# A change to a kernel

A Trainium2 kernel in Tile. Each change is traced through the code before it is run; then its result is given, and at the end why.

## The inputs

From the reference program:

~~~python
D_MODEL = 1024
BATCH = 1
SEQ = 256
DEPTH = 2
HEAD_DIM = 64
D_MIX = D_MODEL
RWKV_HEADS = (3 * D_MIX) // (8 * HEAD_DIM)
D_RWKV = RWKV_HEADS * HEAD_DIM
ATTN_HEADS = (3 * D_MIX) // (8 * HEAD_DIM)
D_ATTN = ATTN_HEADS * HEAD_DIM
D_CONV = D_MIX - D_RWKV - D_ATTN
DECAY_LORA = 32
ICLR_LORA = 32
GATE_LORA = 64
CONV_WIDTH = 31
DILATED_PATTERNS = ((128, 1), (512, 4), (2048, 16))
ATTN_BLOCK = 128
D_FF = 2816
NORM_EPS = 1e-6
RWKV_GN_EPS = 64e-5
CONV_LN_EPS = 1e-5
D_SHIFT = 3 * D_RWKV + DECAY_LORA + ICLR_LORA + GATE_LORA
D_IN = D_SHIFT + 3 * D_ATTN + 2 * D_CONV
DEPTH_2 = 1
D_MIX_2 = D_MODEL
ATTN_WIDTH = D_MIX_2 // 2
CONV_WIDTH_2 = D_MIX_2 // 4
POOL_WIDTH = D_MIX_2 - ATTN_WIDTH - CONV_WIDTH_2
N_ATTN_HEADS = ATTN_WIDTH // HEAD_DIM
POOL_WINDOWS = (2, 4, 8, 16)
N_POOL_GROUPS = len(POOL_WINDOWS)
POOL_GROUP = POOL_WIDTH // N_POOL_GROUPS
CONV_K = 3
MOBA_BLOCK = 256
MOBA_TOP_K = 3
NUM_BUCKETS = 32
MAX_DISTANCE = 1024
LN_EPS = 1e-5
NEG_INF = -1e30
def setup_inputs(seed=0):
    out = dict(first_inputs(seed))
    for name, value in second_inputs(seed + 1).items():
        if name != "x":
            out[name + "_2"] = value
    return out
def setup_inputs(seed=0):
    import zlib
    import numpy as np
    out = dict(_drawn_inputs(seed))
    spreads = {}
    factors = {'rwkv_w2': 4.036,
     'rwkv_k_k': 3.358,
     'rwkv_ln_b': 7.518,
     'attn_q_norm': 5.203,
     'attn_k_norm': 5.025,
     'conv_dw_b': 3.351,
     'conv_ln_b': 7.426,
     'ln1_g_2': 2.835}
    for name, (base, spread) in spreads.items():
        noise = np.random.default_rng([zlib.crc32(name.encode()), seed]).standard_normal(out[name].shape)
        drawn = base * np.exp(spread * noise) if base else spread * noise
        out[name] = __import__('jax').numpy.asarray(drawn.astype(out[name].dtype))
    for name, factor in factors.items():
        out[name] = (out[name] * factor).astype(out[name].dtype)
    return out
~~~

## The kernel

This version passes the check below. Parts that the changes do not touch are left out, as marked.

~~~python
import math
from contextlib import ExitStack
import numpy as np
import concourse.bass as bass
import concourse.tile as tile
from concourse import mybir
from concourse._compat import with_exitstack
F32 = mybir.dt.float32
F32R = mybir.dt.float32r
I32 = mybir.dt.int32
AF = mybir.ActivationFunctionType
OP = mybir.AluOpType
T, DM, ND = 256, 1024, 8
DFF, NF = 2816, 22
NL = 2
H6, H8 = 6, 8
TAPS = 31
FIRST = 2 * 3 * ND + 128
TAIL, AHEAD = 3, 5
XG = 6
OUT = 2
WO = (3, 4, 5, 6, 7, 0, 1, 2)
KO = (0, 2, 4, 6, 1, 3, 5, 7)
EXPH = math.exp(-0.5)
ALPHA = 2.0 ** 0.25
NEG = -1e30
class Pack:
    def __init__(self):
        self.parts, self.at, self.n = [], {}, 0
    def add(self, name, a):
        a = np.asarray(a, np.float32)
        a = a.reshape(a.shape[0], -1)
        if a.shape[0] < 128:
            a = np.concatenate([a, np.zeros((128 - a.shape[0], a.shape[1]), np.float32)])
        self.parts.append(a)
        self.at[name] = (self.n, a.shape[1])
        self.n += a.shape[1]
    def array(self):
        return np.ascontiguousarray(np.concatenate(self.parts, 1))
def _pt(v):
    return v.reshape(-1, 128).T
def _ffn_pack(g, u, d):
    out = np.empty((NF, 128, 3, 1024), np.float32)
    out[:, :, 0] = g.reshape(8, 128, NF, 128).transpose(2, 1, 0, 3).reshape(NF, 128, 1024)
    out[:, :, 1] = u.reshape(8, 128, NF, 128).transpose(2, 1, 0, 3).reshape(NF, 128, 1024)
    out[:, :, 2] = d.reshape(NF, 128, 1024)
    return out.reshape(NF * 128, 3072)
def _cols(w, c0, n):
    return w[:, c0:c0 + n].reshape(-1, 128, n).transpose(1, 0, 2).reshape(128, -1)
# ... lines 50 to 52 left out
def _bucket(n):
    large = 16 + (np.log(np.maximum(n, 1).astype(np.float32) / np.float32(16)) / np.float32(math.log(64.0))
                  * np.float32(16)).astype(np.int32)
    return np.where(n < 16, n, np.minimum(large, 31))
def _alibi(n):
    def pow2(m):
        start = 2.0 ** (-8.0 / m)
        return [start ** (i + 1) for i in range(m)]
    c = 2 ** int(math.floor(math.log2(n)))
    return pow2(c) + pow2(2 * c)[0::2][: n - c]
def _shape_constants():
    p = np.arange(128)
    j = np.arange(128)
    C = {}
# ... lines 67 to 77 left out
    mult = (d >= 0) * ((d <= 128) * 1 + (d % 4 == 0) * 1 + (d % 16 == 0) * 1)
# ... lines 79 to 83 left out
    M = np.zeros((4, 256, 256))
# ... lines 85 to 89 left out
def host_arrays(I):
    I = {n: np.asarray(a) for n, a in I.items()}
    A = {"x": np.ascontiguousarray(I["x"][0].reshape(T, ND, 128).transpose(2, 1, 0)).reshape(128, -1)}
    P = Pack()
    L = [Pack() for l in range(NL)]
    for l in range(NL):
        g = lambda n: I[n][l]
        for n in (1, 2):
            A[f"ffn{n}_{l}"] = _ffn_pack(*[g(f"ffn{n}_w_{s}") for s in ("gate", "up", "down")])
        w = g("w_in")
        A[f"win_{l}"] = np.concatenate([_cols(w, c * 128, 128) for c in ORDER1] + [_cols(w, 2048, 384)], 1)
# ... lines 101 to 111 left out
        L[l].add("qn", np.tile(g("attn_q_norm")[:, None], (2, 1)))
        L[l].add("kn", np.tile(g("attn_k_norm")[:, None], (2, 1)))
# ... lines 114 to 133 left out
    A["pack"] = P.array()
    return A, (P.at, L[0].at)
@with_exitstack
def tile_model(ctx, tc, A, at, out):
    nc = tc.nc
    act, dve, pe, pool = nc.scalar, nc.vector, nc.tensor, nc.gpsimd
    cst = ctx.enter_context(tc.tile_pool(name="cst", bufs=1))
    wts = ctx.enter_context(tc.tile_pool(name="wts", bufs=1))
    xs = ctx.enter_context(tc.tile_pool(name="xs", bufs=1))
    tmp = ctx.enter_context(tc.tile_pool(name="tmp", bufs=1))
    psum = ctx.enter_context(tc.tile_pool(name="psum", bufs=1, space=bass.MemoryType.PSUM))
    dram = ctx.enter_context(tc.tile_pool(name="dram", bufs=1, space=bass.MemoryType.DRAM))
    NB = {"mm": 3, "rk": 2, "at": 3}
    def bank(tag="mm", dt=F32):
        return psum.tile([128, 512], F32, name=tag, bufs=NB[tag])
    NT = {"t1": 7, "r1": 4, "a1": 2, "m2": 2}
    def t1(name="t1", dt=F32, tag="t1"):
        return tmp.tile([128, T], dt, name=name, tag=tag, bufs=NT[tag])
    def r1(name):
        return t1(name, tag="r1")
    def a1(name):
        return t1(name, tag="a1")
    NH = {"rh": 5, "ah": 4}
    def half(name, n=1, tag="rh"):
        t = tmp.tile([128, 384], F32, name=name, tag=tag, bufs=NH[tag])
        return t if n == 1 else t.rearrange("p (n j) -> p n j", n=n)
    N3 = {"t3": 8, "u3": 5, "c3": 5}
    def t3(name, tag="t3", dt=F32):
        return tmp.tile([128, 774 if tag == "t3" else 768], dt, name=name, tag=tag, bufs=N3[tag])
    def u3(name, dt=F32):
        return t3(name, "u3", dt)
    def c3(name):
        return t3(name, "c3")
    def raws():
        return tmp.tile([128, 516], F32, name="raws", bufs=2)
    def tiny(name, tag, n):
        return tmp.tile([128, 24], F32, name=name, tag=tag, bufs=4)[:, :n]
    def ar(name):
        return tmp.tile([128, 1536], F32, name=name, tag="ar", bufs=1)
    def v3(t, n=256):
        return t[:, :3 * n].rearrange("p (f t) -> p f t", f=3)
    pk = cst.tile([128, A["pack"].shape[1]], F32, name="pk")
    nc.sync.dma_start(pk[:, :FIRST], A["pack"][:, :FIRST])
    x = xs.tile([128, ND, T], F32, name="x")
    warm = cst.tile([128, 1], F32, name="warm")
    pool.memset(warm, 0.0)
    act.activation(warm, warm, AF.Silu)
    ones = cst.tile([128, 128], F32, name="ones")
    dve.memset(ones, 1.0)
    eps = {}
    for v in (1e-6, 1e-12, 64e-5, 1e-5):
        e = cst.tile([128, 1], F32, name="eps%d" % len(eps))
        dve.memset(e, v)
        eps[v] = e
    def par(name, i=0, n=1, p0=0, p1=128):
        o, w = at[0][name]
        return pk[p0:p1, o + i:o + i + n]
    def par3(name, a, p0=0, p1=128):
        o, w = at[0][name]
        return pk[p0:p1, o:o + w].rearrange("p (a b) -> p a b", a=a)
    ident = par("ident", 0, 128)
    hsel = par("hsel", 0, 2)
    smask = par3("smask", 4)
    m0, m1 = par("m0"), par("m1")
    mhalf = cst.tile([128, 1], F32, name="mhalf")
    pool.memset(mhalf, -0.5)
    def piece(src, r0, c0, n=1024, centre=False):
        raw = wts.tile([128, 1024], F32, name="raw", bufs=3)
        nc.sync.dma_start(raw[:, :n], src[r0:r0 + 128, c0:c0 + n])
        hi = wts.tile([128, 1024], F32R, name="hi", bufs=6)
        lo = wts.tile([128, 1024], F32R, name="lo", bufs=5)
        if centre:
            m = tmp.tile([128, 2], F32, name="wmean", bufs=3)
            act.activation(raw[:, :n], raw[:, :n], AF.Copy, accum_out=m[:, 0:1])
            act.activation(m[:, 1:2], m[:, 0:1], AF.Copy, scale=-1.0 / n)
            act.activation(hi[:, :n], raw[:, :n], AF.Identity, bias=m[:, 1:2])
            dve.scalar_tensor_tensor(lo[:, :n], raw[:, :n], m[:, 1:2], hi[:, :n].bitcast(F32), op0=OP.add, op1=OP.subtract)
        else:
            act.activation(hi[:, :n], raw[:, :n], AF.Copy)
            dve.tensor_sub(lo[:, :n], raw[:, :n], hi[:, :n].bitcast(F32))
        return hi, lo
    def mm(out, lhsT, rhs, start=True, stop=True):
        pe.matmul(out, lhsT, rhs, start=start, stop=stop, skip_group_check=True)
    def mm3(out, ah, al, bh, bl, start, stop):
        mm(out, ah, bh, start, False)
        mm(out, ah, bl, False, False)
        mm(out, al, bh, False, stop)
    def rsqrt(v, n, tag, eng):
        y, h, t = tiny("ny", tag, n), tiny("nh", tag, n), tiny("nt", tag, n)
        dve.tensor_scalar(y.bitcast(I32), v.bitcast(I32), -0.5, float(0x5F3759DF), op0=OP.mult, op1=OP.add)
        eng.tensor_scalar(h, v, -0.5, None, op0=OP.mult)
        for _ in range(3):
            eng.tensor_tensor(t, y, y, op=OP.mult)
            eng.tensor_tensor(t, t, h, op=OP.mult)
            if eng is dve:
                dve.scalar_tensor_tensor(y, t, 1.5, y, op0=OP.add, op1=OP.mult)
            else:
                pool.tensor_scalar(t, t, 1.5, None, op0=OP.add)
                pool.tensor_tensor(y, y, t, op=OP.mult)
        return y
    def token_rsqrt(ps, n, scale, eps_, tag, eng=pool):
        v = tiny("nv", tag, n)
        act.activation(v, ps, AF.Identity, scale=scale, bias=eps[eps_])
        return rsqrt(v, n, tag, eng)
    def spread(ps, r):
        for c in range(2):
            mm(ps[:, c * 128:c * 128 + 128], r[:, c:c + 1].to_broadcast([128, 128]), ident, c == 0)
    def head_rsqrt(sqs, scale, eps_, b, rb, tag, eng):
        n = 2 * len(sqs)
        for f, sq in enumerate(sqs):
            for c in range(2):
                mm(b[:, c * n + 2 * f:c * n + 2 * f + 2], sq[:, c * 128:c * 128 + 128], hsel, c == 0 and f == 0)
        r = token_rsqrt(b[:, :2 * n], 2 * n, scale, eps_, tag, eng)
        act.activation(rb.rearrange("p c (h i) -> p (c h) i", i=64), r[:, :, None].to_broadcast([128, 2 * n, 64]), AF.Copy)
    def head_spread(ps, rb, f, start=True):
        for c in range(2):
            mm(ps[:, c * 128:c * 128 + 128], rb[:, c, f * 128:f * 128 + 128], ident, start and c == 0)
    def hilo():
        return (xs.tile([128, T], F32R, name="xh", bufs=10), xs.tile([128, T], F32R, name="xl", bufs=11))
    def colsB(ps, w, hl, start):
        hi, lo = w
        for k in KO:
            s = slice(k * 128, k * 128 + 128)
            mm3(ps, hi[:, s], lo[:, s], *hl[k], start=start and k == KO[0], stop=k == KO[-1])
    def colsA(ps, ws, n, hl, half):
        kp = 1024 // n
        s = slice(half * 128, half * 128 + 128)
        for k in range(ND):
            hi, lo = ws[k // kp]
            c = slice((k % kp) * n, (k % kp) * n + n)
            xh, xl = hl[k]
            mm(ps, xh[:, s], hi[:, c], k == 0, False)
            mm(ps, xl[:, s], hi[:, c], False, False)
            mm(ps, xh[:, s], lo[:, c], False, k == ND - 1)
    early = []
    for d in range(0, ND, 2):
        nc.sync.dma_start(x[:, d:d + 2], A["x"][:, d * T:(d + 2) * T].rearrange("p (d t) -> p d t", d=2))
        if d == XG:
            early.append(piece(A["ffn1_0"], 0, 0))
    class Norm:
        def __init__(self, gname):
            self.g, self.hl, self.st = gname, {}, None
        def tile(self, d):
            if not self.hl:
                self.st = bank("at")
            xh, xl = hilo()
            act.activation(xh, x[:, d], AF.Identity, scale=par(self.g, d))
            dve.scalar_tensor_tensor(xl, x[:, d], par(self.g, d), xh.bitcast(F32), op0=OP.mult, op1=OP.subtract)
            sq = t1("sq")
            first = self.g == "norm_ffn10"
            if first and d % 2:
                pool.tensor_tensor(sq, x[:, d], x[:, d], op=OP.mult)
            else:
                act.activation(sq, x[:, d], AF.Square)
            if first and self.hl:
                dve.tensor_tensor(sq, sq, self.sq, op=OP.add)
            if not first or d == ND - 1:
                for c in range(2):
                    mm(self.st[:, c:c + 1], sq[:, c * 128:c * 128 + 128], ones[:, 0:1],
                       (first or not self.hl) and c == 0, len(self.hl) == ND - 1)
            self.sq = sq
            self.hl[d] = (xh, xl)
        def end(self):
            if self.g == "norm_ffn10":
                v, self.r = tiny("lv", "nn", 2), tiny("lr", "nn", 2)
                act.activation(v, self.st[:, :2], AF.Identity, scale=1.0 / DM, bias=eps[1e-6])
                pool.tensor_tensor(self.r, v, mhalf.to_broadcast([128, 2]), op=OP.pow)
            else:
                self.r = token_rsqrt(self.st[:, :2], 2, 1.0 / DM, 1e-6, "nn", dve)
            R = xs.tile([128, T], F32, name="R", bufs=1)
            b = bank("at")
            spread(b[:, :T], self.r)
            act.activation(R, b[:, :T], AF.Copy)
            return R
    def accs(tags=("mm", "mm", "at", "at")):
        return [bank(t).rearrange("p (j t) -> p j t", j=2) for t in tags]
    def split(src, scale=None, to=None):
        hi, lo = to or hilo()
        if scale is None:
            act.activation(hi, src, AF.Copy)
            dve.tensor_sub(lo, src, hi.bitcast(F32))
        else:
            act.activation(hi, src, AF.Identity, scale=scale)
            dve.scalar_tensor_tensor(lo, src, scale, hi.bitcast(F32), op0=OP.mult, op1=OP.subtract)
        return hi, lo
    def ends(parts, finish):
        for i, d in enumerate(KO):
            for e in KO[:AHEAD] if i == 0 else KO[i + AHEAD - 1:i + AHEAD]:
                for p in parts[:-1]:
                    p(e)
            parts[-1](d)
            finish(d)
    def ffn(src, hl, gate, finish, centre=False, tail=TAIL, early=()):
        acc = accs()
        wait = []
        early = list(early)
        fresh = bool(early)
        def down(d, i, wd, hh, hlo):
            s = slice(d * 128, d * 128 + 128)
            mm3(acc[d // 2][:, d % 2], wd[0][:, s], wd[1][:, s], hh, hlo,
                start=(i == 0 and d % 2 == 0), stop=(i == NF - 1))
        for i in range(NF):
            wg, wu, wd = [early.pop() if early else piece(src, i * 128, c * 1024, centre=centre and c == 2) for c in range(3)]
            b = bank("rk").rearrange("p (j t) -> p j t", j=2)
            ks = range(ND) if fresh else KO
            for k, j, w in [(k, j, w) for k in ks for j, w in ((0, wg), (1, wu))] if not fresh else [(k, j, w) for j, w in ((0, wg), (1, wu)) for k in ks]:
                s = slice(k * 128, k * 128 + 128)
                mm3(b[:, j], w[0][:, s], w[1][:, s], *hl[k], start=(k == ks[0] and j == 0), stop=(k == ks[-1]))
            fresh = False
            h = gate(i, b)
            hh = t1("hh", F32R)
            act.activation(hh, h, AF.Copy)
            hlo = t1("hl", F32R)
            dve.tensor_sub(hlo, h, hh.bitcast(F32))
            if wait and i <= NF - tail:
                for d in range(ND):
                    down(d, *wait[0])
                wait.pop()
            wait.append((i, wd, hh, hlo))
        ends([lambda d, w=w: down(d, *w) for w in wait], lambda d: finish(d, acc[d // 2][:, d % 2]))
    def swiglu(R):
        def gate(i, b):
            gu = t3("gu")[:, :512].rearrange("p (j t) -> p j t", j=2)
            dve.tensor_tensor(gu, b, R[:, None, :].to_broadcast([128, 2, T]), op=OP.mult)
            s = t1("s")
            act.activation(s, gu[:, 0], AF.Silu)
            h = t1("h")
            dve.tensor_tensor(h, gu[:, 1], s, op=OP.mult)
            return h
        return gate
    def residual(scale, nxt):
        def finish(d, ps):
            dve.scalar_tensor_tensor(x[:, d], ps, scale, x[:, d], op0=OP.mult, op1=OP.add)
            if nxt is not None:
                nxt.tile(d)
        return finish
    def attend(h, q, k, vtok, bias_of, scale, o=None):
        f, p = h // 2, slice((h % 2) * 64, (h % 2) * 64 + 64)
        bias = tmp.tile([128, T], F32, name="bias", bufs=2)
        nc.sync.dma_start(bias, bias_of[:, h * T:h * T + T])
        ps = bank("at")
        mm(ps[:, 0:128], q(f)[p, 0:128], k(f)[p, 0:128], True)
        mm(ps[:, 128:384], q(f)[p, 128:256], k(f)[p, 0:256], False)
        P = half("P", tag="ah")
        mx = tmp.tile([128, 4], F32, name="mx", bufs=2)
        for i, (c0, c1) in enumerate(((0, 128), (128, 384))):
            dve.tensor_tensor_reduce(P[:, c0:c1], ps[:, c0:c1], bias[:, 256 - (c1 - c0):256], -scale, 3e38,
                                     OP.add, OP.min, mx[:, i:i + 1])
            act.activation(P[:, c0:c1], P[:, c0:c1], AF.Exp, scale=-1.0, bias=mx[:, i:i + 1],
                           accum_out=mx[:, 2 + i:3 + i])
        rc = tmp.tile([128, 2], F32, name="rc", bufs=2)
        dve.reciprocal(rc, mx[:, 2:4])
        dg = a1("dg").rearrange("p (i j) -> p i j", i=2)
        for i in range(2):
            act.activation(dg[:, i], ident, AF.Identity, scale=rc[:, i:i + 1])
        pt = bank("at")
        for j in range(3):
            mm(pt[:, j * 128:j * 128 + 128], P[:, j * 128:j * 128 + 128], dg[:, min(j, 1)], j == 0)
        PT = half("PT", tag="ah")
        act.activation(PT, pt[:, :384], AF.Copy)
        if h % 2 == 0:
            o = bank("at")
        c = slice(h * 64, h * 64 + 64)
        mm(o[p, 0:256], vtok[0][:, c], PT[:, 0:256], True, False)
        mm(o[p, 128:256], vtok[1][:, c], PT[:, 256:384], False, True)
        return o if h % 2 == 0 else split(o[:, :T])
    def relative_bias():
        b = bank("at")
        oh = t1("oh")
        nc.sync.dma_start(oh[:32], A["onehot"])
        mm(b[:8, :T], par("relb", 0, 8, 0, 32), oh[:32])
        eb = half("eb")[:8]
        pool.memset(eb[:, T:], NEG)
        act.activation(eb[:, :T], b[:8, :T], AF.Copy, scale=8.0)
        ebd = dram.tile([8, 384], F32, name="ebd")
# ... lines 409 to 412 left out
        res = dram.tile([128, 8 * T], F32, name="rel")
# ... lines 414 to 423 left out
    def mixers(l, hl, R, rtok):
        W = A[f"win_{l}"]
        lpk = tmp.tile([128, A["pack_0"].shape[1]], F32, name="lpk", bufs=1)
        nc.sync.dma_start(lpk, A[f"pack_{l}"])
        def lpar(name, i=0, n=1, p0=0, p1=128):
            o, w = at[1][name]
            return lpk[p0:p1, o + i:o + i + n]
# ... lines 431 to 433 left out
        omu = tmp.tile([128, 10], F32, name="omu", bufs=2)
# ... lines 435 to 440 left out
                b = bank("rk" if len(tiles) == 1 else "mm")
# ... lines 442 to 450 left out
        mix = [None] * 8
# ... lines 452 to 464 left out
        z = tmp.tile([128, 572], F32, name="z", bufs=1).rearrange("p (j t) -> p j t", j=2)
        pool.memset(z[:, :, 0:30], 0.0)
        def zcols(j):
            b = bank()
            colsB(b[:, 0:T], piece(W, 0, col[19 + j]), hl, True)
            colsB(b[:, T:2 * T], piece(W, 0, col[21 + j]), hl, False)
            gu = raws()[:, :512].rearrange("p (j t) -> p j t", j=2)
            dve.tensor_tensor(gu, b.rearrange("p (j t) -> p j t", j=2), R[:, None, :].to_broadcast([128, 2, T]), op=OP.mult)
            th = t1("th", tag="m2")
            act.activation(th, gu[:, 1], AF.Tanh, scale=0.5)
            dve.scalar_tensor_tensor(z[:, j, 30:], th, 1.0, gu[:, 0], op0=OP.add, op1=OP.mult)
        ca = {}
        def taps(j, k0, k1):
            if k0 == 0:
                ca[j] = tmp.tile([128, T], F32, name="ca", bufs=2)
                act.activation(ca[j], z[:, j, 30:], AF.Identity, scale=lpar("taps", j * TAPS + 30))
            for k in range(k0, min(k1, 30)):
                dve.scalar_tensor_tensor(ca[j], z[:, j, k:k + T], lpar("taps", j * TAPS + k), ca[j], op0=OP.mult, op1=OP.add)
            if k1 > 30:
                act.activation(ca[j], ca[j], AF.Identity, scale=0.5, bias=lpar("conv_dw_b", j))
# ... lines 485 to 498 left out
        E_ = t3("E"); E = E_.rearrange("p (f c t) -> p f c t", f=3, c=2)
# ... lines 500 to 507 left out
        D = tmp.tile([128, 3], F32, name="D", bufs=2)
# ... lines 509 to 511 left out
        ha = tmp.tile([128, 9], F32, name="ha", bufs=2)
# ... lines 513 to 536 left out
        AR = ar("AR").rearrange("p (f c j t) -> p f c j t", f=3, c=2, j=2)
# ... lines 538 to 543 left out
        n6 = lambda t: t[:, :768].rearrange("p (n j) -> p n j", n=6)
        def scores(c, lh, j, mk, dst, tag="rk"):
            for hh in range(2):
                b = bank(tag)[:, :384].rearrange("p (n t) -> p n t", n=3)
                for i, (h, f, p, hc) in enumerate(heads[hh::2]):
                    mm(b[:, i], lh[p, f, c], AR[p, f, c, j], i == 0)
                dve.tensor_tensor(dst[:, hh::2], b, smask[:, mk, None, :].to_broadcast([128, 3, 128]), op=OP.mult)
        def zeroed(name):
            return n6(u3(name))
# ... lines 553 to 559 left out
        gq = tmp.tile([128, 1], F32, name="gq", bufs=2)
        dve.scalar_tensor_tensor(gq, lpar("qn"), 0.125, lpar("kn"), op0=OP.mult, op1=OP.mult)
        def qkcols(name, base):
            t = c3(name)
            for j0, m in ((0, 2), (2, 1)):
                b = bank()
                for j in range(m):
                    colsB(b[:, j * T:j * T + T], piece(W, 0, col[base + j0 + j]), hl, j == 0)
                act.activation(t[:, j0 * T:(j0 + m) * T], b[:, :m * T], AF.Copy)
            return t
        def qknorm(t, gain):
# ... lines 571 to 574 left out
            rb = tmp.tile([128, 768], F32, name="rba", bufs=1).rearrange("p (c n) -> p c n", c=2)
# ... lines 576 to 583 left out
        def head(h, o=None):
            return attend(h, lambda f: q_[:, f * T:f * T + T], lambda f: k_[:, f * T:f * T + T], [va[:, 0], va[:, 1]],
                          A["dbias"], 1.0, o)
        q_ = qkcols("q", 10)
        XM = [n6(t3("XM")) for c in range(2)]
# ... lines 589 to 624 left out
        sysm = [(n, n // 6, n % 6) for n in range(12)]
        b = bank("rk")[:, :192].rearrange("p (n j) -> p n j", n=12)
        for n, c, h in sysm:
            for q in qs:
                mm(b[q, n], XM[c][q, h, q], X32[q, n, 0:16], n == 0)
        A16 = i16("A16")
        act.activation(A16, b, AF.Identity, scale=m1)
        b = bank("rk")[:, :192].rearrange("p (n j) -> p n j", n=12)
        for n, c, h in sysm:
            for q in qs:
# ... lines 635 to 639 left out
        for c in range(2):
            Yf.append(n6(t3("Yf")))
            pool.memset(Yf[c], 0.0)
        XA = t3("XA")[:, :768].rearrange("p (n j) -> p n j", n=12)
        X64, A64 = XA[0:64], XA
        pool.memset(X64, 0.0)
        b = bank("rk")[:, :384].rearrange("p (n j) -> p n j", n=12)
        for n, c, h in sysm:
            for m in (0, 2):
# ... lines 649 to 656 left out
        act.activation(X64[32:64, :, 32:64], X32[32:64], AF.Copy)
        b = bank("rk")[:, :384].rearrange("p (n j) -> p n j", n=12)
        for n, c, h in sysm:
            mm(b[qs[1], n], Y32[qs[1], n], A32[qs[1], n], n == 0)
# ... lines 661 to 665 left out
            act.activation(Yf[c][64:96, :, 96:128], b[64:96, c * 6:c * 6 + 6], AF.Copy)
        va_ = c3("va"); va = va_[:, :768].rearrange("p (c n) -> p c n", c=2)
        ws = [piece(W, 0, 20 * 1024 + i * 768, 768) for i in range(4)]
        for c in range(2):
            b = bank()
            for k in range(ND):
                hi, lo = ws[k // 2]
                cc = slice((k % 2) * 384, (k % 2) * 384 + 384)
                s = slice(c * 128, c * 128 + 128)
                mm(b[:, :384], hl[k][0][:, s], hi[:, cc], k == 0, False)
                mm(b[:, :384], hl[k][1][:, s], hi[:, cc], False, False)
                mm(b[:, :384], hl[k][0][:, s], lo[:, cc], False, k == ND - 1)
            act.activation(va[:, c], b[:, :384], AF.Identity, scale=rtok[:, c:c + 1])
        wo = [piece(A[f"wout_{l}"], k * 128, 0) for k in WO[:2]]
        Vt_ = u3("Vt"); Vt = Vt_[:, :768].rearrange("p (c n) -> p c n", c=2)
        for c in range(2):
            b = bank()
            for f in range(3):
                pe.transpose(b[:, f * 128:f * 128 + 128], vT[:, f, c * 128:c * 128 + 128], ident)
            act.activation(Vt[:, c], b[:, :384], AF.Copy)
        BK_ = u3("BK"); BK = BK_[:, :768].rearrange("p (c n) -> p c n", c=2)
# ... lines 687 to 691 left out
        o0 = head(0)
        Rv, yT_ = [], u3("y")
        yT = v3(yT_)
        def kakr(c):
            ka, kr = zeroed("ka"), zeroed("kr")
            scores(c, Kt, 0, 2, ka, "mm")
            scores(c, Kt, 1, 3, kr, "rk")
            b = bank()
            b2 = bank()[:, :384].rearrange("p (f t) -> p f t", f=3)
            for h, f, p, hc in heads:
                mm(b[:, hc], ka[:, h], Vt[:, c, hc], h == 0)
                mm(b2[p, f], Vt[:, c, hc], kr[:, h], f == 0)
            Rv.append(half("Rv"))
            act.activation(Rv[c], b[:, :384], AF.Copy)
            act.activation(yT[:, :, c * 128:c * 128 + 128], b2, AF.Copy)
        kakr(0)
        mix[3] = head(1, o0)
        for c in range(2):
            b = bank("rk")[:, :384].rearrange("p (n j) -> p n j", n=6)
            for h in range(6):
                mm(b[64:128, h], XM[c][0:64, h, 64:128], X64[:, c * 6 + h], h == 0)
            act.activation(A64[64:128, c * 6:c * 6 + 6], b[64:128], AF.Copy)
        for c in range(2):
            b = bank("rk")[:, :384].rearrange("p (n j) -> p n j", n=6)
            for h in range(6):
                mm(b[0:64, h], A64[64:128, c * 6 + h], Yf[c][64:128, h, 64:128], h == 0)
# ... lines 718 to 722 left out
        taps(0, 24, 31)
        mix[4] = head(3, o1)
        br = [zeroed("br")]
        scores(0, Bt, 1, 1, br[0], "rk")
        br.append(zeroed("br"))
        scores(1, Bt, 1, 1, br[1], "at")
        dve.tensor_tensor(km_[:, :768], rT_[:, :768], km_[:, :768], op=OP.mult)
        taps(1, 0, 8)
        S0 = r1("S0")[:, :192].rearrange("p (f i) -> p f i", f=3)
        def chunk(c):
# ... lines 733 to 742 left out
            U = half("U")
# ... lines 744 to 765 left out
        for f in range(3):
# ... lines 767 to 772 left out
            dve.scalar_tensor_tensor(Dc[:, f], Dc[:, f], lpar("rwkv_ln_b", f), b[:, T:2 * T], op0=OP.add, op1=OP.mult)
            act.activation(gw[:, f], b[:, T:2 * T], AF.Identity, scale=lpar("rwkv_ln_w", f))
        taps(1, 8, 16)
        chunk(1)
        taps(1, 16, 24)
        taps(1, 24, 31)
        mix[5] = head(5, o2)
        b = bank("at")
        for j in range(2):
            mm(b[:, :T], ones, ca[j], j == 0, j == 1)
        b2 = bank("at")
        for j in range(2):
            dve.scalar_tensor_tensor(ca[j], b[:, :T], -1.0 / 256, ca[j], op0=OP.mult, op1=OP.add)
            sq = t1("csq")
            act.activation(sq, ca[j], AF.Square)
            for c in range(2):
                mm(b2[:, c:c + 1], sq[:, c * 128:c * 128 + 128], ones[:, 0:1], j == 0 and c == 0, j == 1)
        rs = bank("at")[:, :T]
        spread(rs, token_rsqrt(b2[:, :2], 2, 1.0 / 256, 1e-5, "nc", dve))
        for j in range(2):
            dve.scalar_tensor_tensor(ca[j], ca[j], lpar("conv_ln_w", j), rs, op0=OP.mult, op1=OP.mult)
            yb = t1("yb")
            act.activation(yb, ca[j], AF.Identity, bias=lpar("conv_ln_b", j))
            th = t1("cth")
            act.activation(th, yb, AF.Tanh, scale=0.5)
            dve.scalar_tensor_tensor(yb, th, 1.0, yb, op0=OP.add, op1=OP.mult)
            mix[6 + j] = split(yb, 0.5)
        yc_ = u3("yc"); yc = v3(yc_)
        ysq_ = u3("ysq"); ysq = v3(ysq_)
        for j0, m in ((0, 2), (2, 1)):
            b = bank("rk")
            for j in range(m):
                f = j0 + j
                mm(b[:, j * T:j * T + T], par("blk", 0, 128), yT[:, f], j == 0)
                dve.scalar_tensor_tensor(yc[:, f], b[:, j * T:j * T + T], -1.0 / 64, yT[:, f], op0=OP.mult, op1=OP.add)
                act.activation(ysq[:, f], yc[:, f], AF.Square)
        rb_ = u3("rby"); rb = rb_[:, :768].rearrange("p (c n) -> p c n", c=2)
        head_rsqrt([ysq[:, f] for f in range(3)], 1.0 / 64, 64e-5, bank("rk"), rb, "nr", dve)
        dve.tensor_tensor(yc_[:, :768], yc_[:, :768], gw_[:, :768], op=OP.mult)
        for j0, m in ((0, 2), (2, 1)):
            b = bank("rk")
            for j in range(m):
                f = j0 + j
                head_spread(b[:, j * T:j * T + T], rb, f, j == 0)
                dve.tensor_tensor(yc[:, f], b[:, j * T:j * T + T], yc[:, f], op=OP.mult)
                dve.tensor_tensor(yc[:, f], yc[:, f], Dc[:, f], op=OP.add)
                mix[f] = split(yc[:, f])
        return mix, wo
    def w_out(src, mix, order, finish, ws=(), centre=False, tags=("mm", "mm", "at", "at"), tail=TAIL):
        acc = accs(tags)
        ws = list(ws)
        def part(d, i):
            s = slice(d * 128, d * 128 + 128)
            mm3(acc[d // 2][:, d % 2], ws[i][0][:, s], ws[i][1][:, s], *mix[order[i]],
                start=(i == 0 and d % 2 == 0), stop=(i == 7))
        for i, k in enumerate(order):
            if i >= len(ws):
                ws.append(piece(src, k * 128, 0, centre=centre))
            if i < 8 - tail:
                for d in range(ND):
                    part(d, i)
        ends([lambda d, i=i: part(d, i) for i in range(8 - tail, 8)], lambda d: finish(d, acc[d // 2][:, d % 2]))
    def finish_out():
        nc.sync.dma_start(out.rearrange("p (d t) -> p d t", d=ND), x)
    nrm = Norm("norm_ffn10")
    for d in range(ND):
        nrm.tile(d)
    for l in range(NL):
        R = nrm.end()
        hl = nrm.hl
        nrm = Norm(f"norm_mix{l}")
        ffn(A[f"ffn1_{l}"], hl, swiglu(R), residual(0.5, nrm), early=early if l == 0 else ())
        if l == 0:
            nc.sync.dma_start(pk[:, FIRST:], A["pack"][:, FIRST:])
        R = nrm.end()
        mix, wo = mixers(l, nrm.hl, R, nrm.r)
        nrm = Norm(f"norm_ffn2{l}")
        w_out(A[f"wout_{l}"], mix, WO, residual(1.0, nrm), wo)
        R = nrm.end()
        hl = nrm.hl
        nrm = Norm(f"norm_ffn1{l + 1}") if l + 1 < NL else None
        ffn(A[f"ffn2_{l}"], hl, swiglu(R), residual(0.5, nrm))
    hl = [split(x[:, d]) for d in range(ND)]
    W = A["win_2"]
    qk = {}
    for f in range(4):
        b = bank()
        colsB(b[:, :T], piece(W, 0, (2 * f) * 1024), hl, True)
        colsB(b[:, T:], piece(W, 0, (2 * f + 1) * 1024), hl, False)
        qk[f] = t3("qk")[:, :512].rearrange("p (j t) -> p j t", j=2)
        act.activation(qk[f], b.rearrange("p (j t) -> p j t", j=2), AF.Copy)
    ws = [piece(W, 0, (8 + i) * 1024) for i in range(4)]
    v2 = [t3("v2")[:, :512] for c in range(2)]
    for c in range(2):
        b = bank()
        colsA(b, ws, 512, hl, c)
        act.activation(v2[c], b, AF.Copy)
    mix = [None] * 8
    def pair():
        t = u3("mx", F32R)
        return t[:, :T], t[:, T:2 * T]
    for f in range(4):
        o = None
        for h in (2 * f, 2 * f + 1):
            o = attend(h, lambda f: qk[f][:, 0], lambda f: qk[f][:, 1], v2, rel[0], 0.125, o)
        mix[f] = o
    for j in range(2):
        b1, b2 = bank(), bank()
        colsB(b1[:, :T], piece(W, 0, (12 + 3 * j) * 1024), hl, True)
        colsB(b1[:, T:], piece(W, 0, (13 + 3 * j) * 1024), hl, False)
        colsB(b2[:, :T], piece(W, 0, (14 + 3 * j) * 1024), hl, True)
        cc = t1("cc")
        act.activation(cc, b1[:, T:], AF.Copy)
        z = c3("z")[:, :572].rearrange("p (j t) -> p j t", j=2)
        pool.memset(z[:, 0, 0:2], 0.0)
        dve.tensor_tensor(z[:, 0, 2:2 + T], b2[:, :T], cc, op=OP.mult)
        c = t1("c2")
        act.activation(c, z[:, 0, 2:2 + T], AF.Identity, scale=par("taps2", j * 3 + 2))
        for k in range(2):
            dve.scalar_tensor_tensor(c, z[:, 0, k:k + T], par("taps2", j * 3 + k), c, op0=OP.mult, op1=OP.add)
        cv = t1("cv")
        dve.tensor_tensor(cv, b1[:, :T], c, op=OP.mult)
        mix[4 + j] = split(cv, to=pair())
    pm = ar("pm").rearrange("p (g t) -> p g t", g=4)
    nc.sync.dma_start(pm, A["poolm"].rearrange("p (g t) -> p g t", g=4))
    ws = [piece(W, 0, (18 + i) * 1024) for i in range(2)]
    pin = t3("pin")[:, :512].rearrange("p (j t) -> p j t", j=2)
    for c in range(2):
        b = bank()
        colsA(b[:, :T], ws, 256, hl, c)
        act.activation(pin[:, c], b[:, :T], AF.Copy)
    pld = t3("pld")[:, :512].rearrange("p (j t) -> p j t", j=2)
    for j in range(2):
        b = bank()
        for hh in range(2):
            g, p = 2 * j + hh, slice(hh * 64, hh * 64 + 64)
            mm(b[p, :T], pin[:, 0, g * 64:g * 64 + 64], pm[:, g, :T], True, False)
            mm(b[p, 128:T], pin[:, 1, g * 64:g * 64 + 64], pm[:, g, T:], False, True)
        act.activation(pld[:, j], b[:, :T], AF.Copy)
    wp = par3("wpool", 2)
    for j in range(2):
        b = bank()
        for hh in range(2):
            p = slice(hh * 64, hh * 64 + 64)
            mm(b[p, :T], wp[p, j], pld[p, j], True)
        mix[6 + j] = split(b[:, :T], par("pool_scale", j), to=pair())
    class LayerNorm:
        def __init__(self, n):
            self.n, self.sq = n, {}
        def centre(self):
            part = [x[:, d] for d in KO]
            while len(part) > 1:
                for i in range(0, len(part), 2):
                    s2 = t1("lsum")
                    dve.tensor_tensor(s2, part[i], part[i + 1], op=OP.add)
                    part[i] = s2
                    yield
                part = part[::2]
            b = bank("at")
            mm(b[:, :T], ones, part[0])
            M = t1("mean")
            act.activation(M, b[:, :T], AF.Copy, scale=ALPHA / DM)
            for d in KO:
                yield
                dve.scalar_tensor_tensor(x[:, d], x[:, d], ALPHA, M, op0=OP.mult, op1=OP.subtract)
        def tile(self, d, ps):
            i = KO.index(d)
            e = KO[i - 1]
            if i == 0:
                self.st = bank("at")
            dve.tensor_tensor(x[:, d], x[:, d], ps, op=OP.add)
            self.sq[d] = t1("lsq")
            act.activation(self.sq[d], x[:, d], AF.Square)
            if i % 2:
                dve.tensor_tensor(self.sq[e], self.sq[e], self.sq[d], op=OP.add)
                for c in range(2):
                    mm(self.st[:, c:c + 1], self.sq[e][:, c * 128:c * 128 + 128], ones[:, 0:1], i == 1 and c == 0, i == ND - 1)
        def end(self, last):
            v, r = tiny("lv", "nn", 2), tiny("lr", "nn", 2)
            act.activation(v, self.st[:, :2], AF.Identity, scale=1.0 / DM, bias=eps[1e-5])
            pool.tensor_tensor(r, v, mhalf.to_broadcast([128, 2]), op=OP.pow)
            R = xs.tile([128, T], F32, name="R", bufs=1)
            b = bank("at")
            spread(b[:, :T], r)
            act.activation(R, b[:, :T], AF.Copy)
            hl = {}
            for d in range(ND) if last else KO:
                dve.scalar_tensor_tensor(x[:, d], x[:, d], par(self.n + "_g", d), R, op0=OP.mult, op1=OP.mult)
                if last:
                    act.activation(x[:, d], x[:, d], AF.Identity, bias=par(self.n + "_b", d))
                    if d % OUT == OUT - 1:
                        e = d + 1 - OUT
                        nc.sync.dma_start(out[:, e * T:(d + 1) * T].rearrange("p (d t) -> p d t", t=T), x[:, e:d + 1])
                else:
                    xh, xl = hilo()
                    act.activation(xh, x[:, d], AF.Identity, bias=par(self.n + "_b", d))
                    dve.scalar_tensor_tensor(xl, x[:, d], par(self.n + "_b", d), xh.bitcast(F32), op0=OP.add, op1=OP.subtract)
                    hl[d] = (xh, xl)
            if not last:
                for d in KO:
                    act.activation(x[:, d], x[:, d], AF.Identity, bias=par(self.n + "_b", d))
            return hl
    ln = LayerNorm("ln1")
    for _ in ln.centre():
        pass
    w_out(A["wout_2"], mix, (4, 5, 6, 7, 0, 1, 2, 3), ln.tile, centre=True, tags=("mm", "mm", "rk", "rk"), tail=3)
    hl = ln.end(False)
    fcw = par3("fcw", 2 * NF)
    ln = LayerNorm("ln2")
    steps = ln.centre()
    def conv_gate(i, b):
        if i > 3:
            next(steps, None)
        a = t3("gu")[:, :512].rearrange("p (j t) -> p j t", j=2)
        for j, c in ((0, NF + i), (1, i)):
            act.activation(a[:, j], b[:, j], AF.Identity, scale=fcw[:, c, 2:3], bias=par("ffn_conv_b", c))
            dve.scalar_tensor_tensor(a[:, j, 1:], b[:, j, :T - 1], fcw[:, c, 1:2], a[:, j, 1:], op0=OP.mult, op1=OP.add)
            dve.scalar_tensor_tensor(a[:, j, 2:], b[:, j, :T - 2], fcw[:, c, 0:1], a[:, j, 2:], op0=OP.mult, op1=OP.add)
        s = t1("s")
        act.activation(s, a[:, 0], AF.Silu)
        h = t1("h")
        dve.tensor_tensor(h, a[:, 1], s, op=OP.mult)
        return h
    ffn(A["ffn_2"], hl, conv_gate, ln.tile, centre=True, tail=3)
    ln.end(True)
def kernel(**inputs):
    import concourse.bacc as _bacc
    import concourse.tile as _tile
    from concourse.bass_utils import run_bass_kernel_spmd as _run
    arrays, at = host_arrays(inputs)
    nc = _bacc.Bacc("TRN2", target_bir_lowering=False, num_devices=1)
    A = {n: nc.dram_tensor(n, a.shape, mybir.dt.from_np(a.dtype), kind="ExternalInput").ap() for n, a in arrays.items()}
    out = nc.dram_tensor("out", (128, ND * T), F32, kind="ExternalOutput").ap()
    with _tile.TileContext(nc) as tc:
        tile_model(tc, A, at, out)
    r = _run(nc, [arrays], core_ids=[0])
    y = np.asarray(r.results[0]["out"]).reshape(128, ND, T)
    return np.ascontiguousarray(y.transpose(2, 1, 0).reshape(1, T, DM))
~~~

## The check

Each version is built for the chip and then run in the instruction-level simulator with its race detector on. The run must end, and the outputs must be finite and agree with the reference within bounds. A version can fail by a data race, a semaphore race, a deadlock, NaN or inf, wrong values, a read of memory that it has not written, or a refusal by the build. The simulator fills memory that was never written with NaN and refuses most reads of bytes that still belong to an earlier tile. Tile gives a tile its slot at its first write; tiles of one tag take their slots in the order in which the code first writes them, while other ready work may be reordered; a deadlock over slots is found when the kernel is built. The race detector takes semaphore waits and drains, with what follows from them, as order. Queue order serves between TensorE's matmuls and transposes, except in the row-tile case below; on another engine it does not order a compute instruction's write after an earlier compute instruction's read, whatever the distance. It also counts as data races, when nothing orders them, two engines on one PSUM bank and 32-partition quadrant, reads included; two matmuls from different row tiles of one tiling mode into one bank and quadrant; and two Pool instructions in which different Q7 cores both read or both write the same 16 partitions, the cores being counted from each operand's start partition. A wait on an engine's compute instruction covers its earlier compute instructions. Most reads of SBUF or PSUM bytes last written under another tensor's name are refused, padding included.

## Change 1, to the kernel above

~~~diff
--- before.py
+++ after.py
@@ -146,7 +146,7 @@
     NB = {"mm": 3, "rk": 2, "at": 3}
     def bank(tag="mm", dt=F32):
         return psum.tile([128, 512], F32, name=tag, bufs=NB[tag])
-    NT = {"t1": 7, "r1": 4, "a1": 2, "m2": 2}
+    NT = {"t1": 5, "r1": 4, "a1": 2, "m2": 2}
     def t1(name="t1", dt=F32, tag="t1"):
         return tmp.tile([128, T], dt, name=name, tag=tag, bufs=NT[tag])
     def r1(name):
@@ -214,10 +214,13 @@
         return hi, lo
     def mm(out, lhsT, rhs, start=True, stop=True):
         pe.matmul(out, lhsT, rhs, start=start, stop=stop, skip_group_check=True)
-    def mm3(out, ah, al, bh, bl, start, stop):
-        mm(out, ah, bh, start, False)
-        mm(out, ah, bl, False, False)
-        mm(out, al, bh, False, stop)
+    def mm3(out, ah, al, b, start, stop):
+        mm(out, ah, b[:, 0], start, False)
+        mm(out, ah, b[:, 1], False, False)
+        mm(out, al, b[:, 0], False, stop)
+    def mm2(out, ah, al, b, start, stop):
+        mm(out[:, 1], al, b[:, 0], start, False)
+        mm(out, ah, b, False, stop)
     def rsqrt(v, n, tag, eng):
         y, h, t = tiny("ny", tag, n), tiny("nh", tag, n), tiny("nt", tag, n)
         dve.tensor_scalar(y.bitcast(I32), v.bitcast(I32), -0.5, float(0x5F3759DF), op0=OP.mult, op1=OP.add)
@@ -249,22 +252,21 @@
         for c in range(2):
             mm(ps[:, c * 128:c * 128 + 128], rb[:, c, f * 128:f * 128 + 128], ident, start and c == 0)
     def hilo():
-        return (xs.tile([128, T], F32R, name="xh", bufs=10), xs.tile([128, T], F32R, name="xl", bufs=11))
+        return xs.tile([128, 2, T], F32R, name="xhl", bufs=11)
     def colsB(ps, w, hl, start):
         hi, lo = w
         for k in KO:
             s = slice(k * 128, k * 128 + 128)
-            mm3(ps, hi[:, s], lo[:, s], *hl[k], start=start and k == KO[0], stop=k == KO[-1])
+            mm3(ps, hi[:, s], lo[:, s], hl[k], start=start and k == KO[0], stop=k == KO[-1])
     def colsA(ps, ws, n, hl, half):
         kp = 1024 // n
         s = slice(half * 128, half * 128 + 128)
         for k in range(ND):
             hi, lo = ws[k // kp]
             c = slice((k % kp) * n, (k % kp) * n + n)
-            xh, xl = hl[k]
-            mm(ps, xh[:, s], hi[:, c], k == 0, False)
-            mm(ps, xl[:, s], hi[:, c], False, False)
-            mm(ps, xh[:, s], lo[:, c], False, k == ND - 1)
+            mm(ps, hl[k][:, 0, s], hi[:, c], k == 0, False)
+            mm(ps, hl[k][:, 0, s], lo[:, c], False, False)
+            mm(ps, hl[k][:, 1, s], hi[:, c], False, k == ND - 1)
     early = []
     for d in range(0, ND, 2):
         nc.sync.dma_start(x[:, d:d + 2], A["x"][:, d * T:(d + 2) * T].rearrange("p (d t) -> p d t", d=2))
@@ -276,9 +278,9 @@
         def tile(self, d):
             if not self.hl:
                 self.st = bank("at")
-            xh, xl = hilo()
-            act.activation(xh, x[:, d], AF.Identity, scale=par(self.g, d))
-            dve.scalar_tensor_tensor(xl, x[:, d], par(self.g, d), xh.bitcast(F32), op0=OP.mult, op1=OP.subtract)
+            xhl = hilo()
+            act.activation(xhl[:, 0], x[:, d], AF.Identity, scale=par(self.g, d))
+            dve.scalar_tensor_tensor(xhl[:, 1], x[:, d], par(self.g, d), xhl[:, 0].bitcast(F32), op0=OP.mult, op1=OP.subtract)
             sq = t1("sq")
             first = self.g == "norm_ffn10"
             if first and d % 2:
@@ -292,7 +294,7 @@
                     mm(self.st[:, c:c + 1], sq[:, c * 128:c * 128 + 128], ones[:, 0:1],
                        (first or not self.hl) and c == 0, len(self.hl) == ND - 1)
             self.sq = sq
-            self.hl[d] = (xh, xl)
+            self.hl[d] = xhl
         def end(self):
             if self.g == "norm_ffn10":
                 v, self.r = tiny("lv", "nn", 2), tiny("lr", "nn", 2)
@@ -308,14 +310,15 @@
     def accs(tags=("mm", "mm", "at", "at")):
         return [bank(t).rearrange("p (j t) -> p j t", j=2) for t in tags]
     def split(src, scale=None, to=None):
-        hi, lo = to or hilo()
+        hl = hilo() if to is None else to
+        hi, lo = hl[:, 0], hl[:, 1]
         if scale is None:
             act.activation(hi, src, AF.Copy)
             dve.tensor_sub(lo, src, hi.bitcast(F32))
         else:
             act.activation(hi, src, AF.Identity, scale=scale)
             dve.scalar_tensor_tensor(lo, src, scale, hi.bitcast(F32), op0=OP.mult, op1=OP.subtract)
-        return hi, lo
+        return hl
     def ends(parts, finish):
         for i, d in enumerate(KO):
             for e in KO[:AHEAD] if i == 0 else KO[i + AHEAD - 1:i + AHEAD]:
@@ -328,28 +331,30 @@
         wait = []
         early = list(early)
         fresh = bool(early)
-        def down(d, i, wd, hh, hlo):
+        def down(d, i, wd, h2):
             s = slice(d * 128, d * 128 + 128)
-            mm3(acc[d // 2][:, d % 2], wd[0][:, s], wd[1][:, s], hh, hlo,
+            mm3(acc[d // 2][:, d % 2], wd[0][:, s], wd[1][:, s], h2,
                 start=(i == 0 and d % 2 == 0), stop=(i == NF - 1))
         for i in range(NF):
             wg, wu, wd = [early.pop() if early else piece(src, i * 128, c * 1024, centre=centre and c == 2) for c in range(3)]
-            b = bank("rk").rearrange("p (j t) -> p j t", j=2)
+            b = [bank(t).rearrange("p (j t) -> p j t", j=2) for t in (("rk", "rk"), ("mm", "at"))[i % 2]]
             ks = range(ND) if fresh else KO
             for k, j, w in [(k, j, w) for k in ks for j, w in ((0, wg), (1, wu))] if not fresh else [(k, j, w) for j, w in ((0, wg), (1, wu)) for k in ks]:
                 s = slice(k * 128, k * 128 + 128)
-                mm3(b[:, j], w[0][:, s], w[1][:, s], *hl[k], start=(k == ks[0] and j == 0), stop=(k == ks[-1]))
+                mm2(b[j], w[0][:, s], w[1][:, s], hl[k], start=(k == ks[0]), stop=(k == ks[-1]))
             fresh = False
-            h = gate(i, b)
-            hh = t1("hh", F32R)
-            act.activation(hh, h, AF.Copy)
-            hlo = t1("hl", F32R)
-            dve.tensor_sub(hlo, h, hh.bitcast(F32))
+            q = t3("q")[:, :512].rearrange("p (j t) -> p j t", j=2)
+            for j in range(2):
+                act.activation(q[:, j], b[j][:, 1], AF.Copy)
+                dve.tensor_tensor(q[:, j], b[j][:, 0], q[:, j], op=OP.add)
+            h = gate(i, q)
+            h2 = tmp.tile([128, 2, T], F32R, name="h2", bufs=3)
+            split(h, to=h2)
             if wait and i <= NF - tail:
                 for d in range(ND):
                     down(d, *wait[0])
                 wait.pop()
-            wait.append((i, wd, hh, hlo))
+            wait.append((i, wd, h2))
         ends([lambda d, w=w: down(d, *w) for w in wait], lambda d: finish(d, acc[d // 2][:, d % 2]))
     def swiglu(R):
         def gate(i, b):
@@ -672,9 +677,9 @@
                 hi, lo = ws[k // 2]
                 cc = slice((k % 2) * 384, (k % 2) * 384 + 384)
                 s = slice(c * 128, c * 128 + 128)
-                mm(b[:, :384], hl[k][0][:, s], hi[:, cc], k == 0, False)
-                mm(b[:, :384], hl[k][1][:, s], hi[:, cc], False, False)
-                mm(b[:, :384], hl[k][0][:, s], lo[:, cc], False, k == ND - 1)
+                mm(b[:, :384], hl[k][:, 0, s], hi[:, cc], k == 0, False)
+                mm(b[:, :384], hl[k][:, 0, s], lo[:, cc], False, False)
+                mm(b[:, :384], hl[k][:, 1, s], hi[:, cc], False, k == ND - 1)
             act.activation(va[:, c], b[:, :384], AF.Identity, scale=rtok[:, c:c + 1])
         wo = [piece(A[f"wout_{l}"], k * 128, 0) for k in WO[:2]]
         Vt_ = u3("Vt"); Vt = Vt_[:, :768].rearrange("p (c n) -> p c n", c=2)
@@ -823,7 +828,7 @@
         ws = list(ws)
         def part(d, i):
             s = slice(d * 128, d * 128 + 128)
-            mm3(acc[d // 2][:, d % 2], ws[i][0][:, s], ws[i][1][:, s], *mix[order[i]],
+            mm3(acc[d // 2][:, d % 2], ws[i][0][:, s], ws[i][1][:, s], mix[order[i]],
                 start=(i == 0 and d % 2 == 0), stop=(i == 7))
         for i, k in enumerate(order):
             if i >= len(ws):
@@ -869,8 +874,7 @@
         act.activation(v2[c], b, AF.Copy)
     mix = [None] * 8
     def pair():
-        t = u3("mx", F32R)
-        return t[:, :T], t[:, T:2 * T]
+        return u3("mx", F32R)[:, :2 * T].rearrange("p (j t) -> p j t", j=2)
     for f in range(4):
         o = None
         for h in (2 * f, 2 * f + 1):
@@ -964,10 +968,9 @@
                         e = d + 1 - OUT
                         nc.sync.dma_start(out[:, e * T:(d + 1) * T].rearrange("p (d t) -> p d t", t=T), x[:, e:d + 1])
                 else:
-                    xh, xl = hilo()
-                    act.activation(xh, x[:, d], AF.Identity, bias=par(self.n + "_b", d))
-                    dve.scalar_tensor_tensor(xl, x[:, d], par(self.n + "_b", d), xh.bitcast(F32), op0=OP.add, op1=OP.subtract)
-                    hl[d] = (xh, xl)
+                    hl[d] = hilo()
+                    act.activation(hl[d][:, 0], x[:, d], AF.Identity, bias=par(self.n + "_b", d))
+                    dve.scalar_tensor_tensor(hl[d][:, 1], x[:, d], par(self.n + "_b", d), hl[d][:, 0].bitcast(F32), op0=OP.add, op1=OP.subtract)
             if not last:
                 for d in KO:
                     act.activation(x[:, d], x[:, d], AF.Identity, bias=par(self.n + "_b", d))
~~~

### Trace

1. The hunks, in order.
 - `NT`: tag "t1" goes from 7 slots to 5 (1 KiB per partition each).
 - `mm3` takes one `[128, 2, T]` operand. The new `mm2` issues two matmuls over a whole bank.
 - `hilo()` gives one F32R tile `xhl` of 2 KiB, bufs=11, in place of `xh` (10) and `xl` (11).
 - `colsB`, `colsA` and the `va` loop index `hl[k][:, 0]` and `[:, 1]`; the order of the cross products is swapped.
 - `Norm.tile`, `split`, `pair` and `LayerNorm.end` write the two halves of one tile.
 - `ffn`: `b` becomes two banks, "rk","rk" for even i and "mm","at" for odd i. A new "t3" tile `q` gathers the sums. `h2` (bufs=3) replaces `hh` and `hl` of tag "t1".
 - `w_out` passes `mix[order[i]]` whole.

2. `mm2` arithmetic. `mm(out[:, 1], al, b[:, 0], start, False)` writes columns 256-511 and, at the first k, carries the start flag. Does the later `mm(out, ah, b, False, stop)` add stale data in columns 0-255? The Trainium skill's PSUM page says a first matmul clears the bits of the whole 2 KiB bank in the quadrants written. All 128 partitions are written, so columns 0-255 are clear and are overwritten with ah·bh, while columns 256-511 add ah·bl to al·bh. For later k both halves accumulate. The output is 512 fp32, exactly one bank. Each `b[j]` has its own bank, so `start=(k == ks[0])` for both j clears nothing foreign. The sum `q = b[0] + b[1]` is the same three products as before. Closed.

3. Engines reading those banks. `act.activation(q[:, j], b[j][:, 1], AF.Copy)` and `dve.tensor_tensor(q[:, j], b[j][:, 0], q[:, j])` touch one bank from two engines. The DVE instruction reads the `q` that ACT wrote, so Tile must wait between them. It has a single PSUM input, which is legal. `q` is SBUF and its 512 columns are all written before `gate` reads them; `conv_gate` writes another tile, `a`. No fault.

4. PSUM slots in `ffn`. `acc` is first written in `down` at i = 1, after `b` of i = 1. Tag "mm": `b` of i=1, then acc[0], acc[1], three of three. Tag "at": `b` of i=1, then acc[2], acc[3], three of three. At i=3 the slots of `b` of i=1 are free, since its readers ran before `gate(1)`. In `ends`, `nxt.tile` takes an "at" bank once `b` of i=21 is read. This works if slots come from a free pool rather than in strict rotation. The passing code shows the former: the first `lsum` stays live until the fifth `lsum` add, a later first write of the same tag, while several "t1" tiles per trip pass through seven slots.

5. `h2` has bufs=3. At i=19 the condition `i <= NF - tail` is 19 <= 19, so `down` consumes trip 18 and pops; trips 19, 20 and 21 then remain, three tiles. Three suffice for `tail=3` and `TAIL` = 3.

6. `xhl` slots. In the last block eight `hl` tiles are live and `attend` splits give four more, 12 against 11. Is that a cycle? The third and earlier mixes fit; the fourth waits for the conv and pool projections to read `hl`. Those use "mm" banks, `piece` tiles, "t1", "c3", "t3" and "ar" tiles, and `pair()` on "u3", none of which is an `xhl` first write. They are other ready work and can go ahead. The limits of `xh` before were tighter (10). Closed.

7. Operand shapes. `pair()` gives a view of 512 columns as `[128, 2, 256]`, so `b[:, 0]` is valid in `mm3`. `to is None` replaces a truth test. `colsA` uses `hl[k][:, 0, s]` as the stationary operand, 128 columns. All are valid.

8. Space. "t1" gives back 2 KiB, `xhl` adds 1 KiB, `h2` adds 6 KiB: a growth of 5 KiB per partition. The total cannot be formed, because widths of `pk` and `lpk` lie in omitted lines.

9. Tag "t1" with 5 slots. Users on the printed lines: `sq`, `s`, `h`, `oh`, `csq`, `yb`, `cth`, `cc`, `c2`, `cv`, `lsum`, `mean`, `lsq`. In `Norm.tile` at most the new `sq` and the previous one matter. In the conv branch `cc`, `c2`, `cv` are three. `LayerNorm.tile` keeps two `lsq` live. For `ln1`, `centre` alone holds four `lsum` and writes a fifth: exactly 5. These close.

10. The last `ffn`, with `conv_gate`: `if i > 3: next(steps, None)` comes before `s = t1("s")` and `h = t1("h")`. How many "t1" tiles are live at once? By trips:
 - i=4: the first call writes the first `lsum` (`part[0]`).
 - i=5: the second (`part[2]`). Live: 2 `lsum`, then `s`, `h`: 4.
 - i=6: the third. Live: 3, then `s`, `h`: 5.
 - i=7: the fourth. Live: 4 `lsum`; `act.activation(s, a[:, 0], AF.Silu)` takes slot five.
 - still i=7: `dve.tensor_tensor(h, a[:, 1], s, op=OP.mult)` first writes `h` while reading `s`, so it needs a sixth slot.

11. Can any of the five be freed before `h` of trip 7? `s` is released only after the very instruction that needs the slot. The first two `lsum` are read by the fifth `lsum` add, at i=8, and the other two by the sixth, at i=9. Those adds first write tiles of the same tag that come after `h` of trip 7 in code order, so they cannot take slots ahead of it. `h` waits for an `lsum` release, and that release waits for a tile queued behind `h`. This is a cycle on every schedule.

12. Check against the old constant of 7: at trip 7 the peak was 4 `lsum` plus `h`, `hh` and `hl`, which is 7, exactly the old size. Moving `hh` and `hl` to `h2` lowers the peak to 4 + `s` + `h` = 6, not 5. The count agrees with the passing code.

13. Weighing. The arithmetic, PSUM use, `h2`, `xhl` and operands close. The space growth is an open but lesser risk. The slot cycle on "t1" at i=7 of the final `ffn` is certain from printed lines, and slot deadlocks are found when the kernel is built. The forecast is a deadlock.

Verdict before the run: it deadlocks (chance of passing: 4 in 100).

### Result

The version deadlocked.

~~~text
DeadlockException: Deadlock detected!
Tile h_14707 (needed by I-14708, InstTensorTensor from kernel.py::997) is waiting for a slot of tag 't1' of pool 'tmp' (bufs=5); all of that tag's slots are held by lsum_14396, lsum_14496, lsum_14596, lsum_14696, s_14705.
Tile hi_15146 (needed by I-15148, InstActivation from kernel.py::212) is waiting for a slot of tag 'hi' (without tag= or offset=, a tile's tag is its name) of pool 'wts' (bufs=6); all of that tag's slots are held by hi_14650, hi_14750, hi_14850, hi_14950, hi_15050, hi_15140.
Tile lo_15141 (needed by I-15143, InstTensorTensor from kernel.py::213) is waiting for a slot of tag 'lo' (without tag= or offset=, a tile's tag is its name) of pool 'wts' (bufs=5); all of that tag's slots are held by lo_14651, lo_14751, lo_14851, lo_14951, lo_15051.
Tile raw_15237 (needed by I-15238, InstDMACopy from kernel.py::202) is waiting for a slot of tag 'raw' (without tag= or offset=, a tile's tag is its name) of pool 'wts' (bufs=3); all of that tag's slots are held by raw_15138, raw_15144, raw_15150.
If the tiles on a line above must be live at the same time, raise bufs= for their tag or give some of them another tag.
  line 1009, in kernel: with _tile.TileContext(nc) as tc:
~~~

## Trying a fix

Steps 10 and 11 found this. In trip 7 of the last `ffn`, `h_14707` is the sixth tile for 't1' (bufs=5), behind the four `lsum` and `s_14705`. The `hi`, `lo` and `raw` waits follow. `Silu` in place on `a` spares a slot without more SBUF.

~~~diff
--- before.py
+++ after.py
@@ -992,8 +992,7 @@
             dve.scalar_tensor_tensor(a[:, j, 1:], b[:, j, :T - 1], fcw[:, c, 1:2], a[:, j, 1:], op0=OP.mult, op1=OP.add)
             dve.scalar_tensor_tensor(a[:, j, 2:], b[:, j, :T - 2], fcw[:, c, 0:1], a[:, j, 2:], op0=OP.mult, op1=OP.add)
-        s = t1("s")
-        act.activation(s, a[:, 0], AF.Silu)
+        act.activation(a[:, 0], a[:, 0], AF.Silu)
         h = t1("h")
-        dve.tensor_tensor(h, a[:, 1], s, op=OP.mult)
+        dve.tensor_tensor(h, a[:, 1], a[:, 0], op=OP.mult)
         return h
     ffn(A["ffn_2"], hl, conv_gate, ln.tile, centre=True, tail=3)
~~~

Trip 7 now holds four `lsum` and `h`, exactly five. `split` releases `h` before the fifth `lsum` of trip 8, and two leaves go after that add; trip 9 repeats this. The `lsq` pairs need fewer. `a[:, 0]` is fully written before the in-place activation, and its reader depends on it. No space is added. The open risk is the 5 KiB growth of the change, whose total rests on omitted widths, so a pass is likely. Chance of passing: 85 in 100.

The patched version passed the check.

The pass confirms that five `t1` slots serve `conv_gate` once `Silu` writes over `a[:, 0]`, and that the 5 KiB growth fits; the patched version was not run on a chip. The patch cures the fault by needing one tile fewer. It keeps every part of the change. The `s` in `swiglu` can stay, since no `lsum` is live there.

## Why change 1 failed

The deciding rule is the check's: tiles of one tag are first written in code order, so a sum that would free two leaves cannot overtake the `h` that stands before it. An input also keeps its slot until the instruction that reads it is done. Before the change the same `conv_gate` and `centre` ran under `"t1": 7`, which exactly covered four `lsum` with `h`, `hh` and `hl`.

On a chip. The build stops while the instructions are being ordered, so no program exists and nothing reaches a chip.

The trace in hindsight. The forecast was right, and steps 10 and 11 decided it. Step 1 is wrong in two details that do not bear on the result. Only the second matmul of `mm2` covers a whole bank; the first writes `out[:, 1]`, which is half of it. And `colsB` passes `hl[k]` whole to `mm3` and keeps its order of products; `colsA` and the `va` loop index the halves themselves and swap the order. Step 2 writes the sum as `q = b[0] + b[1]`, but those are the gate bank and the up bank: the code adds the two halves of one bank, `b[j][:, 0]` and `b[j][:, 1]`, into `q[:, j]`. That sum is the three products that the step names. Step 8 left the space total open because of widths in omitted lines; the patched version keeps the same tile sizes and slot counts and builds, so that doubt is settled. Steps 4 and 6 assumed that slots come from a free pool and that ready work overtakes the fourth `xhl` tile; the patched version keeps `xhl` at 11 and the same banks and builds, which agrees. Step 9 covers printed users of `t1`; the patched version keeps 5 slots and passes, so any users in omitted lines fit as well.

To carry over. When a tag's `bufs` is cut, even if some of its tiles moved elsewhere, recount the peak at every remaining user, including generators such as `centre` whose tiles stay live across several calls and interleave with the gate's own tiles, and where an instruction's input and its first-written output are both of that tag, count them together.
